# A change to a kernel

A Trainium2 kernel in Tile. Each change is traced through the code before it is run; then its result is given, and at the end why.

## The inputs

From the reference program:

~~~python
D_MODEL = 4096
BATCH = 1
SEQ = 256
DEPTH = 1
HD_A = 64
H_A = D_MODEL // 128
H_KV = H_A // 8
GROUP = H_A // H_KV
WIDTH_A = H_A * HD_A
WINDOW = 128
BLK = WINDOW
H_B = D_MODEL // 256
DK = 128
DV = 128
WIDTH_B = H_B * DV
CONV_K = 4
CHUNK = 64
C_CONV = 2 * H_B * DK + H_B * DV
EPS = 1e-6
SPLIT_SIZES = (WIDTH_A, H_KV * HD_A, H_KV * HD_A, WIDTH_A, C_CONV, WIDTH_B, H_B, H_B, D_MODEL, D_MODEL)
N_IN = 2 * WIDTH_A + 2 * H_KV * HD_A + C_CONV + WIDTH_B + 2 * H_B + 2 * D_MODEL
kernel_name = 'hybrid_swa_sink_alibi_gated_deltanet_gated_merge'
_drawn_inputs = setup_inputs
def setup_inputs(seed: int = 0) -> dict:
    key = jax.random.key(seed)
    ks = jax.random.split(key, 13)
    f32 = jnp.float32
    x = jax.random.normal(ks[0], (BATCH, SEQ, D_MODEL), f32)
    pre_norm_g = 1.0 + 0.02 * jax.random.normal(ks[1], (DEPTH, D_MODEL), f32)
    w_in = jax.random.normal(ks[2], (DEPTH, D_MODEL, N_IN), f32) * (D_MODEL ** -0.5)
    sinks = jax.random.normal(ks[3], (DEPTH, H_A), f32)
    conv_w = jax.random.normal(ks[4], (DEPTH, CONV_K, C_CONV), f32) * (CONV_K ** -0.5)
    a_log = jnp.log(jax.random.uniform(ks[5], (DEPTH, H_B), f32, 1.0, 16.0))
    dt = jnp.exp(jax.random.uniform(ks[6], (DEPTH, H_B), f32, math.log(1e-3), math.log(1e-1)))
    dt_bias = dt + jnp.log(-jnp.expm1(-dt))
    gdn_norm_g = 1.0 + 0.02 * jax.random.normal(ks[7], (DEPTH, DV), f32)
    w_pa = jax.random.normal(ks[8], (DEPTH, WIDTH_A, D_MODEL), f32) * (WIDTH_A ** -0.5)
    w_pb = jax.random.normal(ks[9], (DEPTH, WIDTH_B, D_MODEL), f32) * (WIDTH_B ** -0.5)
    w_o = jax.random.normal(ks[10], (DEPTH, D_MODEL, D_MODEL), f32) * (D_MODEL ** -0.5)
    post_norm_g = 1.0 + 0.02 * jax.random.normal(ks[11], (DEPTH, D_MODEL), f32)
    return {'x': x, 'pre_norm_g': pre_norm_g, 'w_in': w_in, 'sinks': sinks, 'conv_w': conv_w,
            'a_log': a_log, 'dt_bias': dt_bias, 'gdn_norm_g': gdn_norm_g, 'w_pa': w_pa,
            'w_pb': w_pb, 'w_o': w_o, 'post_norm_g': post_norm_g}
def setup_inputs(seed=0):
    import zlib
    import numpy as np
    out = dict(_drawn_inputs(seed))
    spreads = {}
    factors = {}
    for name, (base, spread) in spreads.items():
        noise = np.random.default_rng([zlib.crc32(name.encode()), seed]).standard_normal(out[name].shape)
        drawn = base * np.exp(spread * noise) if base else spread * noise
        out[name] = jnp.asarray(drawn.astype(out[name].dtype))
    for name, factor in factors.items():
        out[name] = (out[name] * factor).astype(out[name].dtype)
    return out
~~~

## The kernel

This version passes the check below.

~~~python
from contextlib import ExitStack
import concourse.bass as bass
import concourse.tile as tile
from concourse import mybir
from concourse.masks import make_identity
from concourse._compat import with_exitstack
F32 = mybir.dt.float32
F32R = mybir.dt.float32r
AF = mybir.ActivationFunctionType
ALU = mybir.AluOpType
AX = mybir.AxisListType
PSUM = bass.MemoryType.PSUM
P = 128
T = 256
D = 4096
KT = D // P
WIDTH = 2048
KTB = WIDTH // P
H_A = 32
HD = 64
H_B = 16
EPS = 1e-6
NEG = -1e30
WARM = 8
PACED = 4
STEP = 1.5
STEP_UNITS = (6, 14)
HELD = 8
OFF_QA = 0
OFF_KVA = 2048
OFF_ZA = 2560
OFF_QB = 4608
OFF_KB = 6656
OFF_VB = 8704
OFF_ZB = 10752
OFF_BA = 12800
OFF_GA = 12832
OFF_GB = 16928
def last(ap, n):
    return ap.unsqueeze(2).broadcast_to([ap.shape[0], ap.shape[1], n])
def mid(ap, n):
    return ap.unsqueeze(1).broadcast_to([ap.shape[0], n, ap.shape[1]])
@with_exitstack
def tile_hybrid_mixer(
    ctx: ExitStack,
    tc: tile.TileContext,
    x: bass.AP,
    xT: bass.AP,
    pre_g: bass.AP,
    w_in: bass.AP,
    sinks: bass.AP,
    conv_w: bass.AP,
    a_log: bass.AP,
    dt_bias: bass.AP,
    gdn_g: bass.AP,
    w_pa: bass.AP,
    w_pb: bass.AP,
    w_o: bass.AP,
    post_g: bass.AP,
    out: bass.AP,
):
    nc = tc.nc
    V, S, G, PE = nc.vector, nc.scalar, nc.gpsimd, nc.tensor
    cp = ctx.enter_context(tc.tile_pool(name="consts", bufs=1, side="left"))
    wp = ctx.enter_context(tc.tile_pool(name="weights", bufs=3, side="left"))
    ev = ctx.enter_context(tc.tile_pool(name="evac", bufs=4, side="left"))
    mp = ctx.enter_context(tc.tile_pool(name="psmain", bufs=5, space=PSUM))
    sp = ctx.enter_context(tc.tile_pool(name="psside", bufs=3, space=PSUM))
    dp = ctx.enter_context(tc.tile_pool(name="scratch", bufs=1, space=bass.MemoryType.DRAM))
    hpool = tc.tile_pool(name="hpool", bufs=1, side="right")
    hp = hpool.__enter__()
    hT = hp.tile([P, KT, 512], F32R, name="hT")
    gbpool = tc.tile_pool(name="gbpool", bufs=1, side="right")
    gbp = gbpool.__enter__()
    gb = gbp.tile([P, KTB, T], F32, name="gb")
    ident = cp.tile([P, P], F32, name="ident")
    make_identity(nc, ident)
    ones = cp.tile([P, P], F32, name="ones")
    G.memset(ones, 1.0)
    sgt = cp.tile([P, P], F32, name="sgt")
    G.affine_select(out=sgt, in_=ones, pattern=[[-1, P]], compare_op=ALU.is_gt, fill=0.0, base=0, channel_multiplier=1)
    triu = cp.tile([P, P], F32, name="triu")
    G.affine_select(out=triu, in_=ones, pattern=[[1, P]], compare_op=ALU.is_ge, fill=0.0, base=0, channel_multiplier=-1)
    xinit = cp.tile([P, 256], F32, name="xinit")
    G.memset(xinit, 0.0)
    for m in range(4):
        G.memset(xinit[32 * m:32 * m + 32, 8 * m:256:33], 1.0)
    dm = cp.tile([P, 3, P], F32, name="dm")
    G.iota(dm[:, 1], pattern=[[1, P]], base=0, channel_multiplier=-1, allow_small_or_imprecise_dtypes=True)
    G.affine_select(out=dm[:, 0], in_=dm[:, 1], pattern=[[-1, P]], compare_op=ALU.is_ge, fill=NEG, base=0, channel_multiplier=1)
    G.affine_select(out=dm[:, 2], in_=dm[:, 1], pattern=[[-1, P]], compare_op=ALU.is_ge, fill=NEG, base=0, channel_multiplier=1)
    G.iota(dm[:, 1], pattern=[[1, P]], base=-P, channel_multiplier=-1, allow_small_or_imprecise_dtypes=True)
    G.affine_select(out=dm[:, 1], in_=dm[:, 1], pattern=[[1, P]], compare_op=ALU.is_gt, fill=NEG, base=0, channel_multiplier=-1)
    R = cp.tile([P, T], F32, name="R")
    rstd = cp.tile([P, 2], F32, name="rstd")
    cw = cp.tile([P, 192], F32, name="cw")
    beta = cp.tile([P, 2, H_B], F32, name="beta")
    gl = cp.tile([P, 2, H_B], F32, name="gl")
    egc = cp.tile([P, H_B], F32, name="egc")
    negc = cp.tile([P, H_B], F32, name="negc")
    etail = cp.tile([P, H_B], F32, name="etail")
    gdg = cp.tile([P, 1], F32, name="gdg")
    sink = cp.tile([P, H_A], F32, name="sink")
    pgT = cp.tile([P, KT], F32, name="pgT")
    ghi = cp.tile([P, 2, H_B], F32R, name="ghi")
    glo = cp.tile([P, 2, H_B], F32R, name="glo")
    sgr = cp.tile([P, P], F32R, name="sgr")
    first_act = S.copy(sgr, sgt).ins
    mhalf = cp.tile([P, 8], F32, name="mhalf")
    G.memset(mhalf, -0.5)
    phalf = cp.tile([P, 8], F32, name="phalf")
    G.memset(phalf, 0.5)
    chains = []
    def spawn(chain):
        n = next(chain, None)
        if n is not None:
            chains.append([chain, n - 1])
    def advance(entry):
        if entry[1] > 0:
            entry[1] -= 1
            return True
        n = next(entry[0], None)
        if n is None:
            return False
        entry[1] = n - 1
        return True
    def tick():
        for entry in list(chains):
            if not advance(entry):
                chains.remove(entry)
    def drain():
        while chains:
            tick()
    def urgent(level):
        return tc.high_priority(offset=1000000 * level)
    newest = {}
    unit = [0]
    def split(raw, extra=False):
        if extra:
            both = wp.tile([P, 4, 512], F32R, name="both", tag="raw")
            hi, lo = both[:, 0:2], both[:, 2:4]
        else:
            hi = wp.tile([P, 2, 512], F32R, name="hi")
            lo = wp.tile([P, 2, 512], F32R, name="lo")
        with urgent(2):
            newest["hi"] = S.copy(hi, raw).ins
            newest["lo"] = V.tensor_tensor(lo, raw, hi.bitcast(F32), op=ALU.subtract).ins
        return hi, lo
    def split_first(raw, kt):
        hi = wp.tile([P, 2, 512], F32R, name="hi")
        lo = wp.tile([P, 2, 512], F32R, name="lo")
        with urgent(2):
            for i in range(2):
                x_part(0, kt + i)
                with tc.issue_after(lead[0]):
                    lead[0] = S.copy(hi[:, i], raw[:, i]).ins
                with tc.issue_after(lead[1]):
                    lead[1] = V.tensor_tensor(lo[:, i], raw[:, i], hi[:, i].bitcast(F32), op=ALU.subtract).ins
        return hi, lo
    def load(w, k4, cols, pieces=1):
        raw = wp.tile([P, 4, 512], F32, name="raw")
        src = w[k4 * 512:(k4 + 1) * 512, cols].rearrange("(k p) n -> p k n", p=P)
        n = 4 // pieces
        for i in range(pieces):
            newest["load"] = nc.sync.dma_start(raw[:, i * n:i * n + n], src[:, i * n:i * n + n]).ins
            if pieces == 4 and i == 0:
                x_half(1)
        return raw
    def gemm(w, col0, mov, nkt, first=False):
        ps = [mp.tile([P, 512], F32, name="mm") for _ in range(4)]
        for k4 in range(nkt // 4):
            raw = load(w, k4, slice(col0, col0 + 512), (4, 2)[k4] if first and k4 < 2 else 1)
            if first:
                x_load(k4 + 1)
            if first and k4 == 0:
                parts = [split_first(raw[:, 2 * u:2 * u + 2], 2 * u) for u in range(2)]
            for u in range(2):
                if first and k4 == 0:
                    hi, lo = parts[u]
                elif first and k4 < PACED:
                    i = 4 * k4 + 2 * u - 3
                    with tc.issue_after(x_ins[i][0]), tc.issue_after(x_ins[i][1]):
                        hi, lo = split(raw[:, 2 * u:2 * u + 2])
                else:
                    hi, lo = split(raw[:, 2 * u:2 * u + 2])
                order = [(nt, kk) for nt in range(4) for kk in range(2)]
                if first and k4 == 0:
                    order = [(nt, kk) for kk in range(2) for nt in range(4)]
                for nt, kk in order:
                    c = slice(nt * P, nt * P + P)
                    kt = 4 * k4 + 2 * u + kk
                    m = mov(kt)
                    if kt == nkt - 1:
                        PE.matmul(ps[nt][:, T:512], lo[:, kk, c], m[:, 0:T], start=False, stop=False, skip_group_check=True)
                        PE.matmul(ps[nt], hi[:, kk, c], m, start=False, stop=True, skip_group_check=True)
                    elif first and kt == 0 and nt == 0:
                        with tc.issue_after(newest["warm"]):
                            PE.matmul(ps[nt], hi[:, kk, c], m, start=True, stop=False, skip_group_check=True)
                            newest["product"] = PE.matmul(ps[nt][:, T:512], lo[:, kk, c], m[:, 0:T], start=False, stop=False, skip_group_check=True).ins
                    else:
                        PE.matmul(ps[nt], hi[:, kk, c], m, start=(kt == 0), stop=False, skip_group_check=True)
                        newest["product"] = PE.matmul(ps[nt][:, T:512], lo[:, kk, c], m[:, 0:T], start=False, stop=False, skip_group_check=True).ins
                unit[0] = 2 * k4 + u
                tick()
        return ps
    def fold(dst, ps):
        with urgent(1):
            cr = ev.tile([P, T], F32, name="cr")
            S.copy(cr, ps[:, T:512])
            if dst is None:
                V.tensor_tensor(cr, ps[:, 0:T], cr, op=ALU.add)
            else:
                S.copy(dst, ps[:, 0:T])
                V.tensor_tensor(dst, dst, cr, op=ALU.add)
        return cr
    def scale_tokens(ap):
        V.tensor_tensor(ap, ap, mid(R, ap.shape[1]), op=ALU.mult)
    def movh(kt):
        return hT[:, kt]
    wpool = tc.tile_pool(name="delta", bufs=1, side="right")
    ws = wpool.__enter__()
    def side(shape=(4, P)):
        t = sp.tile([P, 512], F32, name="sd")
        return t.rearrange("p (a b) -> p a b", a=shape[0])
    gbf = gb.rearrange("p a b -> p (a b)")
    bar = gbf[:, 0:1024].rearrange("p (a b) -> p a b", a=KT)
    bt = gbf[0:64, 1024:1536]
    bah = []
    al = ws.tile([P, H_B], F32, name="al")
    db = ws.tile([P, H_B], F32, name="db")
    xtags = ["kT", "c4", "c4", "qT", "vn", "w", "o", "B"]
    xt = {}
    def x_load(p):
        if p > 7:
            return
        xt[p] = ws.tile([P, 4, T], F32, name=f"xt{p}", tag=xtags[p], bufs=2 if xtags[p] == "c4" else 1)
        if p:
            nc.sync.dma_start(xt[p], xT[:, 4 * p:4 * p + 4])
        else:
            x_half(0)
    def x_half(j):
        nc.sync.dma_start(xt[0][:, 2 * j:2 * j + 2], xT[:, 2 * j:2 * j + 2])
    def x_part(p, j):
        kt = 4 * p + j
        with urgent(2), ExitStack() as es:
            for l in lead:
                es.enter_context(tc.issue_after(l))
            ih = S.mul(hT[:, kt, 0:T], xt[p][:, j], pgT[:, kt:kt + 1]).ins
            il = V.scalar_tensor_tensor(hT[:, kt, T:512], xt[p][:, j], pgT[:, kt:kt + 1], hT[:, kt, 0:T].bitcast(F32), op0=ALU.mult, op1=ALU.subtract).ins
        if p:
            x_ins.append((ih, il))
        else:
            lead[:] = [ih, il]
    lead = []
    x_ins = []
    xsum = ws.tile([P, 4, T], F32, name="xsum", tag="blx")
    def x_squares(p):
        if p == 0:
            sq = xsum
        else:
            sq = ws.tile([P, 4, T], F32, name="sq", tag="sg")
        with tc.issue_after(x_ins[-1][0]):
            S.activation(sq, xt[p], AF.Square)
        if p:
            with tc.issue_after(x_ins[-1][1]):
                V.tensor_tensor(xsum, xsum, sq, op=ALU.add)
    def row_scale():
        ms = ws.tile([P, 2], F32, name="ms")
        xs1 = ws.tile([P, T], F32, name="xs")
        V.tensor_reduce(xs1, xsum.rearrange("p a t -> p t a"), axis=AX.X, op=ALU.add)
        pt = sp.tile([P, 512], F32, name="sd")
        for c in range(2):
            PE.matmul(pt[:, c:c + 1], xs1[:, c * P:(c + 1) * P], ones[:, 0:1], start=True, stop=True)
        V.tensor_scalar(ms, pt[:, 0:2], 1.0 / D, EPS, op0=ALU.mult, op1=ALU.add)
        G.tensor_tensor(rstd, ms, mhalf[:, 0:2], op=ALU.pow)
        pt = sp.tile([P, 512], F32, name="sd")
        for c in range(2):
            rb = ws.tile([P, P], F32, name="rb", bufs=2)
            V.tensor_scalar(rb, ones, rstd[:, c:c + 1], None, op0=ALU.mult)
            PE.matmul(pt[:, c * P:(c + 1) * P], rb, ident, start=True, stop=True)
        V.tensor_copy(R, pt[:, 0:T])
    warm = sp.tile([P, 512], F32, name="sd")
    def start_chain():
        x_load(0)
        nc.scalar.dma_start(pgT, pre_g)
        with urgent(3):
            for i in range(WARM):
                t = PE.matmul(warm[:, 0:P], ident, ident, start=True, stop=True)
        newest["warm"] = t.ins
        lead[:] = [first_act]
        yield 1
        for p in range(1, 8):
            lead[:] = [newest["product"]] if p < PACED else []
            x_part(p, 0)
            x_part(p, 1)
            yield 1
            lead[:] = [newest["product"]] if p < PACED else []
            x_part(p, 2)
            x_part(p, 3)
            if p >= 3:
                x_squares(p - 3)
            if p < 7:
                yield 1
        for p in range(5, 8):
            x_squares(p)
        yield 1
        with tc.issue_after(newest["load"]):
            nc.sync.dma_start(bar, w_in[:, OFF_BA:OFF_BA + 32].rearrange("(k p) n -> p k n", p=P))
            nc.sync.dma_start(cw, conv_w)
            nc.sync.dma_start(al, a_log[0, :].partition_broadcast(P))
            nc.sync.dma_start(db, dt_bias[0, :].partition_broadcast(P))
            nc.sync.dma_start(sink, sinks[0, :].partition_broadcast(P))
            nc.sync.dma_start(gdg, gdn_g)
        row_scale()
        yield 2
        for i in range(2):
            b = ws.tile([P, 16, 64], F32R, name=f"bah{i}", tag=("dec", "blx")[i])
            with tc.issue_after(newest["lo"]), tc.issue_after(newest["hi"]):
                S.copy(b[:, :, 0:32], bar[:, 16 * i:16 * i + 16])
                V.tensor_tensor(b[:, :, 32:64], bar[:, 16 * i:16 * i + 16], b[:, :, 0:32].bitcast(F32), op=ALU.subtract)
            bah.append(b)
        yield 1
        ps = sp.tile([P, 512], F32, name="sd")
        for kt in range(KT):
            PE.matmul(ps[0:64], bah[kt // 16][:, kt % 16], hT[:, kt], start=(kt == 0), stop=(kt == KT - 1))
        S.copy(bt, ps[0:64])
        yield 2
        pt = sp.tile([P, 512], F32, name="sd")
        for c in range(4):
            PE.transpose(pt[:, c * 64:(c + 1) * 64], bt[:, c * P:(c + 1) * P], ident[0:64, 0:64])
        ab4 = ws.tile([P, 4, 64], F32, name="pr")
        V.tensor_copy(ab4.rearrange("p a b -> p (a b)"), pt[:, 0:256])
        ab = ws.tile([P, 2, 32], F32, name="ab")
        V.tensor_tensor(ab, ab4[:, 2:4, 0:32], ab4[:, 0:2, 32:64], op=ALU.add)
        V.tensor_tensor(ab, ab, ab4[:, 2:4, 32:64], op=ALU.add)
        V.tensor_tensor(ab, ab, ab4[:, 0:2, 0:32], op=ALU.add)
        V.tensor_tensor(ab, ab, last(rstd, 32), op=ALU.mult)
        S.activation(beta, ab[:, :, 0:16], AF.Sigmoid)
        z = ws.tile([P, 2, H_B], F32, name="z")
        V.tensor_tensor(z, ab[:, :, 16:32], mid(db, 2), op=ALU.add)
        e = ws.tile([P, 2, H_B], F32, name="e")
        V.scalar_tensor_tensor(e, z, -1.0, z, op0=ALU.mult, op1=ALU.min)
        S.activation(e, e, AF.Exp)
        S.activation(al, al, AF.Exp)
        t = ws.tile([P, 2, H_B], F32, name="t")
        V.tensor_scalar(t, e, 2.0, None, op0=ALU.add)
        V.reciprocal(t, t)
        V.tensor_tensor(t, t, e, op=ALU.mult)
        t2 = ws.tile([P, 2, H_B], F32, name="t2")
        V.tensor_tensor(t2, t, t, op=ALU.mult)
        acc = ws.tile([P, 2, H_B], F32, name="acc")
        V.tensor_scalar(acc, t2, 2.0 / 17, 2.0 / 15, op0=ALU.mult, op1=ALU.add)
        for n in (13, 11, 9, 7, 5, 3, 1):
            V.tensor_tensor(acc, acc, t2, op=ALU.mult)
            V.tensor_scalar(acc, acc, 2.0 / n, None, op0=ALU.add)
        V.tensor_tensor(acc, acc, t, op=ALU.mult)
        V.scalar_tensor_tensor(acc, z, 0.0, acc, op0=ALU.max, op1=ALU.add)
        V.scalar_tensor_tensor(gl, acc, -1.0, mid(al, 2), op0=ALU.mult, op1=ALU.mult)
        V.tensor_copy(ghi, gl)
        V.tensor_tensor(glo, gl, ghi.bitcast(F32), op=ALU.subtract)
        yield 11
        pt = sp.tile([P, 512], F32, name="sd")
        PE.matmul(pt[:, 0:H_B], triu, gl[:, 1], start=True, stop=True)
        PE.matmul(pt[:, H_B:2 * H_B], sgt, gl[:, 0], start=True, stop=True)
        S.activation(egc, pt[:, 0:H_B], AF.Exp)
        S.activation(etail, pt[:, H_B:2 * H_B], AF.Exp)
        V.tensor_scalar(negc, egc, -1.0, None, op0=ALU.mult)
    cin = ws.tile([P, 4, 260], F32, name="cin")
    V.memset(cin[:, :, 0:4], 0.0)
    xd = ws.tile([P, 2, 4, P], F32, name="xd")
    G.memset(xd, 0.0)
    def conv_silu(ps, tbase, dst):
        for nt in range(4):
            fold(cin[:, nt, 4:260], ps[nt])
        scale_tokens(cin[:, :, 4:260])
        for nt in range(4):
            for j in range(4):
                w = cw[:, j * 48 + tbase + nt:j * 48 + tbase + nt + 1]
                src = cin[:, nt, 1 + j:1 + j + T]
                if j == 0:
                    S.mul(dst[:, nt], src, w)
                else:
                    V.scalar_tensor_tensor(dst[:, nt], src, w, dst[:, nt], op0=ALU.mult, op1=ALU.add)
        sg = ws.tile([P, 4, T], F32, name="sg")
        S.activation(sg, dst, AF.Sigmoid)
        V.tensor_tensor(dst, dst, sg, op=ALU.mult)
    def gate_silu(ps, dst, pool):
        for nt in range(4):
            fold(dst[:, nt], ps[nt])
        scale_tokens(dst)
        sg = pool.tile([P, 4, T], F32, name="sg")
        S.activation(sg, dst, AF.Sigmoid)
        V.tensor_tensor(dst, dst, sg, op=ALU.mult)
    def keys_chain(st, ps):
        h0 = st["h0"]
        kT = ws.tile([P, 4, T], F32, name="kT")
        st["kT"] = kT
        conv_silu(ps, 16 + h0, kT)
        yield 4 if h0 else 8
        dec = ws.tile([P, 2, 4, P], F32, name="dec")
        st["dec"] = dec
        for ch in range(2):
            gms = []
            for part in (ghi, glo):
                gm = ws.tile([P, 4, P], F32R, name="gm", tag="mt", bufs=2)
                V.tensor_tensor(gm, mid(triu, 4), last(part[:, ch, h0:h0 + 4].bitcast(F32), P), op=ALU.mult)
                gms.append(gm.rearrange("p a b -> p (a b)"))
            yield 2
            pt = sp.tile([P, 512], F32, name="sd")
            PE.matmul(pt, sgr, gms[0], start=True, stop=False)
            PE.matmul(pt, sgr, gms[1], start=False, stop=True)
            S.activation(dec[:, ch], pt.rearrange("p (a b) -> p a b", a=4), AF.Exp)
            G.affine_select(out=dec[:, ch], in_=dec[:, ch], pattern=[[0, 4], [1, P]], compare_op=ALU.is_ge, fill=0.0, base=0, channel_multiplier=-1)
        yield 1
        B = ws.tile([P, 2, 4, P], F32, name="B")
        k2 = ws.tile([P, 2, 4], F32, name="k2")
        brk = ws.tile([P, 2, 4], F32, name="brk")
        nk = ws.tile([P, 2, 4], F32, name="nk")
        st["brk"], st["nk"] = brk, nk
        for ch in range(2):
            cs = slice(ch * P, ch * P + P)
            pt = side()
            for h in range(4):
                PE.matmul(pt[:, h], kT[:, h, cs], kT[:, h, cs], start=True, stop=True)
            jk = ws.tile([P, 4, P], F32, name="jk")
            for h in range(4):
                V.scalar_tensor_tensor(jk[:, h], pt[:, h], 1.0, ident, op0=ALU.mult, op1=ALU.mult, accum_out=k2[:, ch, h:h + 1])
            V.tensor_scalar(k2[:, ch], k2[:, ch], EPS, None, op0=ALU.add)
            V.reciprocal(brk[:, ch], k2[:, ch])
            V.tensor_tensor(brk[:, ch], brk[:, ch], beta[:, ch, h0:h0 + 4], op=ALU.mult)
            for h in range(4):
                V.scalar_tensor_tensor(B[:, ch, h], pt[:, h], brk[:, ch, h:h + 1], dec[:, ch, h], op0=ALU.mult, op1=ALU.mult)
            yield 1
        G.tensor_tensor(nk.rearrange("p a b -> p (a b)"), k2.rearrange("p a b -> p (a b)"), phalf, op=ALU.pow)
        d1 = dp.tile([4, 8, 32, 32], F32, name="d1", bufs=2)
        Bv = B.rearrange("p a b c -> p (a b) c")
        for j in range(4):
            js = slice(32 * j, 32 * j + 32)
            nc.sync.dma_start(d1[j].rearrange("n a b -> a n b"), Bv[js, :, js])
        bl = ws.tile([P, 1024], F32, name="blx")
        for m in range(4):
            nc.sync.dma_start(bl[32 * m:32 * m + 32], d1.rearrange("j n a b -> (j n) (a b)"))
        yield 2
        V.memset(bl[:, 0:1024:33], -1.0)
        bl3 = bl.rearrange("p (a b) -> p b a", b=32)
        xs = ws.tile([P, 256], F32, name="xs")
        V.tensor_copy(xs, xinit)
        xs3 = xs.rearrange("p (a b) -> p a b", b=32)
        spent = 0.0
        for i in range(1, 32):
            pr = ws.tile([P, 8, 32], F32, name="pr")
            with tc.issue_after(newest["lo"]):
                V.tensor_tensor(pr[:, :, 0:i + 1], xs3[:, :, 0:i + 1], mid(bl3[:, i, 0:i + 1], 8), op=ALU.mult)
                V.tensor_reduce(xs3[:, :, i], pr[:, :, 0:i + 1], axis=AX.X, op=ALU.add, negate=True)
            spent += 0.38 + 0.017 * i
            if spent > STEP:
                spent = 0.0
                yield 1
                while not STEP_UNITS[0] <= unit[0] <= STEP_UNITS[1]:
                    yield 1
        d2 = dp.tile([4, 8, 32, 32], F32, name="d2", bufs=2)
        d2f = d2.rearrange("j n a b -> (j n) (a b)")
        for m in range(4):
            nc.sync.dma_start(d2f[:, 256 * m:256 * m + 256], xs[32 * m:32 * m + 32])
        xdv = xd.rearrange("p a b c -> p (a b) c")
        for j in range(4):
            js = slice(32 * j, 32 * j + 32)
            nc.sync.dma_start(xdv[js, :, js], d2[j].rearrange("n a b -> a n b"))
        for j in range(4):
            G.memset(Bv[32 * j:32 * j + 32, :, 0:32 * j + 32], 0.0)
        yield 3
        X = ws.tile([P, 2, 4, P], F32, name="blx")
        st["X"] = X
        mt, cur, yd = [], [], []
        for ch in range(2):
            y = ws.tile([P, 4, P], F32, name="yd", tag="mt", bufs=2)
            V.transpose(y.rearrange("p a b -> p (a b)"), xd[:, ch].rearrange("p a b -> p (a b)"))
            yd.append(y)
        yield 5
        for ch in range(2):
            pt = side()
            for h in range(4):
                PE.matmul(pt[:, h, 0:96], B[:, ch, h], yd[ch][:, h, 0:96], start=True, stop=True)
            m = ws.tile([P, 4, P], F32, name="mt", bufs=2)
            S.copy(m[:, :, 0:96], pt[:, :, 0:96])
            S.copy(X[:, ch], xd[:, ch])
            mt.append(m)
            cur.append(xd[:, ch])
        yield 2
        vv = ws.tile([P, 2, 4, P], F32, name="vv", tag="o")
        for r in range(3):
            k, n = (P, 96, 64)[r], 96 - 32 * r
            cs = slice(P - n, P)
            for ch in range(2):
                pt = side()
                for h in range(4):
                    PE.matmul(pt[0:n, h, cs], mt[ch][0:k, h, 0:n], cur[ch][0:k, h, cs], start=True, stop=True)
                if r < 2:
                    cur[ch] = vv[:, ch]
                    S.copy(vv[0:n, ch, :, cs], pt[0:n, :, cs])
                Xs = X[0:n, ch, :, cs]
                V.tensor_tensor(Xs, Xs, pt[0:n, :, cs], op=ALU.add if r == 1 else ALU.subtract)
            yield 2
        st["X ready"] = True
    def values_chain(st, ps):
        h0, kT = st["h0"], st["kT"]
        vT = ws.tile([P, 4, T], F32, name="c4", bufs=2)
        conv_silu(ps, 32 + h0, vT)
        yield 9
        nk, brk = st["nk"], st["brk"]
        vn = ws.tile([P, 2, 4, P], F32, name="vn")
        for ch in range(2):
            pt = side()
            for h in range(4):
                PE.transpose(pt[:, h], vT[:, h, ch * P:ch * P + P], ident)
            V.tensor_tensor(vn[:, ch], pt, last(nk[:, ch], P), op=ALU.mult)
        kk = ws.tile([P, 4, P], F32, name="kt", tag="jk")
        pt = side()
        for h in range(4):
            PE.transpose(pt[:, h], kT[:, h, 0:P], ident)
        V.tensor_tensor(kk, pt, last(etail[:, h0:h0 + 4], P), op=ALU.mult)
        yield 2
        while "X ready" not in st:
            yield 1
        X = st["X"]
        w = ws.tile([P, 2, 4, P], F32, name="w")
        pt = side()
        for h in range(4):
            PE.matmul(pt[:, h], X[:, 0, h], vn[:, 0, h], start=True, stop=True)
        V.tensor_tensor(w[:, 0], pt, last(brk[:, 0], P), op=ALU.mult)
        yield 2
        s1 = ws.tile([P, 4, P], F32, name="st")
        pt = side()
        for h in range(4):
            PE.matmul(pt[:, h], kk[:, h], w[:, 0, h], start=True, stop=True)
        S.copy(s1, pt)
        yield 2
        pt = side()
        for h in range(4):
            PE.matmul(pt[:, h], kT[:, h, P:T], s1[:, h], start=True, stop=True)
        for h in range(4):
            V.scalar_tensor_tensor(vn[:, 1, h], pt[:, h], negc[:, h0 + h:h0 + h + 1], vn[:, 1, h], op0=ALU.mult, op1=ALU.add)
        yield 2
        pt = side()
        for h in range(4):
            PE.matmul(pt[:, h], X[:, 1, h], vn[:, 1, h], start=True, stop=True)
        V.tensor_tensor(w[:, 1], pt, last(brk[:, 1], P), op=ALU.mult)
        st["w"], st["s1"] = w, s1
        yield 1
        st["w ready"] = True
    def queries_chain(st, ps):
        h0, kT, dec = st["h0"], st["kT"], st["dec"]
        qT = ws.tile([P, 4, T], F32, name="qT")
        conv_silu(ps, h0, qT)
        yield 7
        q2 = ws.tile([P, 2, 4], F32, name="q2")
        for ch in range(2):
            cs = slice(ch * P, ch * P + P)
            pt = side()
            for h in range(4):
                PE.transpose(pt[:, h], qT[:, h, cs], ident)
            jk = ws.tile([P, 4, P], F32, name="jk")
            for h in range(4):
                S.activation(jk[:, h], pt[:, h], AF.Square, accum_out=q2[:, ch, h:h + 1])
            pt = side()
            for h in range(4):
                PE.matmul(pt[:, h], kT[:, h, cs], qT[:, h, cs], start=True, stop=True)
            V.tensor_tensor(dec[:, ch], dec[:, ch], pt, op=ALU.mult)
            yield 1
        yield 1
        while "w ready" not in st:
            yield 1
        w, s1 = st["w"], st["s1"]
        o = ws.tile([P, 2, 4, P], F32, name="o")
        st["o"] = o
        o2 = ws.tile([P, 2, 4], F32, name="o2")
        f = ws.tile([P, 2, 4], F32, name="f")
        for ch in range(2):
            if ch == 1:
                pq = side()
                for h in range(4):
                    PE.matmul(pq[:, h], qT[:, h, P:T], s1[:, h], start=True, stop=True)
                V.tensor_tensor(o[:, 1], pq, last(egc[:, h0:h0 + 4], P), op=ALU.mult)
            pt = side()
            for h in range(4):
                PE.matmul(pt[:, h], dec[:, ch, h], w[:, ch, h], start=True, stop=True)
            if ch == 0:
                S.copy(o[:, 0], pt)
            else:
                V.tensor_tensor(o[:, 1], o[:, 1], pt, op=ALU.add)
            jk = ws.tile([P, 4, P], F32, name="jk")
            for h in range(4):
                S.activation(jk[:, h], o[:, ch, h], AF.Square, accum_out=o2[:, ch, h:h + 1])
            yield 1
        V.tensor_scalar(q2, q2, P * EPS, P * EPS * EPS, op0=ALU.mult, op1=ALU.add)
        V.scalar_tensor_tensor(o2, o2, 1.0 / P, q2, op0=ALU.mult, op1=ALU.add)
        G.tensor_tensor(f.rearrange("p a b -> p (a b)"), o2.rearrange("p a b -> p (a b)"), mhalf, op=ALU.pow)
        for ch in range(2):
            V.tensor_tensor(o[:, ch], o[:, ch], last(f[:, ch], P), op=ALU.mult)
        yield 3
        st["o ready"] = True
    def output_chain(st, ps):
        h0 = st["h0"]
        gz = ws.tile([P, 4, T], F32, name="c4", bufs=2)
        gate_silu(ps, gz, ws)
        yield 3
        while "o ready" not in st:
            yield 1
        o = st["o"]
        for hh in range(2):
            pt = side((2, T))
            for h in range(2):
                for ch in range(2):
                    PE.transpose(pt[:, h, ch * P:ch * P + P], o[:, ch, 2 * hh + h], ident)
            s = slice(2 * hh, 2 * hh + 2)
            V.scalar_tensor_tensor(gb[:, h0 + 2 * hh:h0 + 2 * hh + 2], pt, gdg, gz[:, s], op0=ALU.mult, op1=ALU.mult)
    spawn(start_chain())
    for gi in range(4):
        st = {"h0": 4 * gi}
        for chain, off in ((keys_chain, OFF_KB), (values_chain, OFF_VB), (queries_chain, OFF_QB), (output_chain, OFF_ZB)):
            ps = gemm(w_in, off + 512 * gi, movh, KT, first=(gi == 0 and off == OFF_KB))
            spawn(chain(st, ps))
    def split_gated(src, dst):
        for k in range(0, KTB, 4):
            S.copy(dst[:, k:k + 4, 0:T], src[:, k:k + 4])
            V.tensor_tensor(dst[:, k:k + 4, T:512], src[:, k:k + 4], dst[:, k:k + 4, 0:T].bitcast(F32), op=ALU.subtract)
    def gate(ps, dst):
        for nt in range(4):
            fold(dst[:, nt], ps[nt])
        scale_tokens(dst)
        S.activation(dst, dst, AF.Sigmoid)
    ps = gemm(w_in, OFF_GB, movh, KT)
    drain()
    wpool.__exit__(None, None, None)
    mpool = tc.tile_pool(name="mpool", bufs=1, side="left")
    mm_ = mpool.__enter__()
    m = [mm_.tile([P, 4, T], F32, name=f"m{c}") for c in range(8)]
    gate(ps, m[0])
    gspool = tc.tile_pool(name="gbsplit", bufs=1, side="right")
    gsp = gspool.__enter__()
    gbs = gsp.tile([P, KTB, 512], F32R, name="gbs")
    split_gated(gb, gbs)
    for c in range(1, 8):
        gate(gemm(w_in, OFF_GB + 512 * c, movh, KT), m[c])
    for c in range(8):
        ps = gemm(w_pb, 512 * c, lambda kt: gbs[:, kt], KTB)
        for nt in range(4):
            y = fold(None, ps[nt])
            with urgent(1):
                V.tensor_tensor(m[c][:, nt], m[c][:, nt], y, op=ALU.mult)
    gspool.__exit__(None, None, None)
    gbpool.__exit__(None, None, None)
    gapool = tc.tile_pool(name="gapool", bufs=1, side="right")
    gap = gapool.__enter__()
    ga = gap.tile([P, KTB, T], F32, name="ga")
    apool = tc.tile_pool(name="attn", bufs=1, side="right")
    ap = apool.__enter__()
    kv = ap.tile([P, 4, T], F32, name="kv")
    kx = ap.tile([P, 2, T], F32, name="kx")
    vt = ap.tile([P, 2, T], F32, name="vt")
    def kv_chain(ps):
        for nt in range(4):
            fold(kv[:, nt], ps[nt])
        scale_tokens(kv)
        nc.sync.dma_start(kx[0:64], kv[64:128, 0:2])
        nc.sync.dma_start(kx[64:128], kv[0:64, 0:2])
        yield 3
        pt = side((2, T))
        for c in range(2):
            for t in range(2):
                PE.transpose(pt[:, c, t * P:t * P + P], kv[:, 2 + t, c * P:c * P + P], ident)
        S.copy(vt, pt)
    def za_chain(st, ps):
        gz = ap.tile([P, 4, T], F32, name="gz")
        st["gz"] = gz
        gate_silu(ps, gz, ap)
        yield 1
    def qa_chain(st, ps):
        q = ap.tile([P, 4, T], F32, name="q")
        for nt in range(4):
            fold(q[:, nt], ps[nt])
        scale_tokens(q)
        yield 2
        st["q"] = q
        for nt in range(4):
            spawn(heads_chain(st, nt))
            yield 3
    def heads_chain(st, nt):
        g, q, gz = st["g"], st["q"], st["gz"]
        hs = slice(8 * g + 2 * nt, 8 * g + 2 * nt + 2)
        s = ap.tile([P, 2, 384], F32, name="s", bufs=2)
        pts = [sp.tile([P, 512], F32, name="sd") for _ in range(2)]
        for qs, ds, n in ((slice(0, P), slice(0, P), P), (slice(P, T), slice(P, 384), T)):
            for par in range(2):
                rows = slice(64 * par, 64 * par + 64)
                ks = (kv if par == g % 2 else kx)[rows, g // 2]
                PE.matmul(pts[par][:, ds], q[rows, nt, qs], ks[:, 0:n], start=True, stop=True)
        for par in range(2):
            slope = 2.0 ** (-8.0 * (8 * g + 2 * nt + par + 1) / H_A)
            V.scalar_tensor_tensor(s[:, par], dm.rearrange("p a b -> p (a b)"), 8.0 * slope, pts[par][:, 0:384], op0=ALU.mult, op1=ALU.add)
        nm = ap.tile([P, 2, 2], F32, name="nm", bufs=2)
        sm = ap.tile([P, 2, 2], F32, name="sm", bufs=2)
        es = ap.tile([P, 2, 2], F32, name="es", bufs=2)
        V.tensor_reduce(nm[:, 0], s[:, :, 0:P], axis=AX.X, op=ALU.max)
        V.tensor_reduce(nm[:, 1], s[:, :, P:384], axis=AX.X, op=ALU.max)
        V.scalar_tensor_tensor(nm, nm, HD ** -0.5, mid(sink[:, hs], 2), op0=ALU.mult, op1=ALU.max)
        V.tensor_scalar(nm, nm, -1.0, None, op0=ALU.mult)
        V.tensor_tensor(es, nm, mid(sink[:, hs], 2), op=ALU.add)
        S.activation(es, es, AF.Exp)
        for par in range(2):
            for b, cs in ((0, slice(0, P)), (1, slice(P, 384))):
                S.activation(s[:, par, cs], s[:, par, cs], AF.Exp, bias=nm[:, b, par:par + 1], scale=HD ** -0.5, accum_out=sm[:, b, par:par + 1])
        V.tensor_tensor(sm, sm, es, op=ALU.add)
        V.reciprocal(sm, sm)
        V.tensor_tensor(s[:, :, 0:P], s[:, :, 0:P], last(sm[:, 0], P), op=ALU.mult)
        V.tensor_tensor(s[:, :, P:384], s[:, :, P:384], last(sm[:, 1], T), op=ALU.mult)
        yield 5
        pT = []
        for par in range(2):
            pt = sp.tile([P, 512], F32, name="sd")
            for j in range(3):
                PE.transpose(pt[:, j * P:j * P + P], s[:, par, j * P:j * P + P], ident)
            t = ap.tile([P, 384], F32, name="pT", bufs=2)
            S.copy(t, pt[:, 0:384])
            pT.append(t)
        yield 2
        po = sp.tile([P, 512], F32, name="sd")
        vg = slice(64 * g, 64 * g + 64)
        for kb, ps_, qs in ((0, slice(0, T), slice(0, T)), (1, slice(T, 384), slice(P, T))):
            for par in range(2):
                rows = slice(64 * par, 64 * par + 64)
                PE.matmul(po[rows, qs], vt[:, kb, vg], pT[par][:, ps_], start=(kb == 0), stop=(kb == 1), skip_group_check=True)
        V.tensor_tensor(ga[:, 4 * g + nt], po[:, 0:T], gz[:, nt], op=ALU.mult)
        yield 1
    spawn(kv_chain(gemm(w_in, OFF_KVA, movh, KT)))
    for g in range(4):
        st = {"g": g}
        spawn(za_chain(st, gemm(w_in, OFF_ZA + 512 * g, movh, KT)))
        spawn(qa_chain(st, gemm(w_in, OFF_QA + 512 * g, movh, KT)))
    ps = gemm(w_in, OFF_GA, movh, KT)
    drain()
    apool.__exit__(None, None, None)
    aspool = tc.tile_pool(name="gasplit", bufs=1, side="right")
    asp = aspool.__enter__()
    gas = asp.tile([P, KTB, 512], F32R, name="gas")
    sa = [asp.tile([P, 4, T], F32, name="sa")]
    gate(ps, sa[0])
    split_gated(ga, gas)
    for c in range(1, 8):
        sa.append(ga[:, 4 * (c % 4):4 * (c % 4) + 4])
    def merge(c):
        ps = gemm(w_pa, 512 * c, lambda kt: gas[:, kt], KTB)
        for nt in range(4):
            y = fold(None, ps[nt])
            with urgent(1):
                V.tensor_tensor(y, y, sa[c][:, nt], op=ALU.mult)
                V.tensor_tensor(m[c][:, nt], m[c][:, nt], y, op=ALU.add)
    for c in range(1, 8):
        gate(gemm(w_in, OFF_GA + 512 * c, movh, KT), sa[c])
        merge(c - 1)
    merge(7)
    aspool.__exit__(None, None, None)
    gapool.__exit__(None, None, None)
    hpool.__exit__(None, None, None)
    mspool = tc.tile_pool(name="msplit", bufs=1, side="right")
    msp = mspool.__enter__()
    ms = [msp.tile([P, 4, 512], F32R, name=f"ms{c}") for c in range(8)]
    for c in range(8):
        S.copy(ms[c][:, :, 0:T], m[c])
        V.tensor_tensor(ms[c][:, :, T:512], m[c], ms[c][:, :, 0:T].bitcast(F32), op=ALU.subtract)
    mpool.__exit__(None, None, None)
    op_ = ctx.enter_context(tc.tile_pool(name="outp", bufs=1, side="left"))
    u = op_.tile([P, 2, D], F32, name="u")
    xr = op_.tile([P, 2, D], F32, name="xr")
    pg = op_.tile([P, D], F32, name="pg")
    so = op_.tile([P, 2, 9], F32, name="so")
    G.memset(so[:, :, 8:9], EPS)
    def out_mm(ps, t, kt, hi, lo):
        mt = ms[kt // 4][:, kt % 4]
        ts = slice(t * P, t * P + P)
        tl = slice(T + t * P, T + t * P + P)
        PE.matmul(ps[t], mt[:, ts], hi, start=(kt == 0), stop=False)
        PE.matmul(ps[t], mt[:, ts], lo, start=False, stop=False)
        PE.matmul(ps[t], mt[:, tl], hi, start=False, stop=(kt == KT - 1))
    def out_squares(ps, t, ec):
        jk = op_.tile([P, 512], F32, name="jk")
        S.activation(jk, ps[t], AF.Square, scale=D ** -0.5, accum_out=so[:, t, ec:ec + 1])
    def out_scale(ps, t, ec):
        cs = slice(512 * ec, 512 * ec + 512)
        V.tensor_tensor(u[:, t, cs], ps[t], pg[:, cs], op=ALU.mult)
    def finish(ps, t):
        sr = op_.tile([P, 1], F32, name="sr", bufs=2)
        ro = op_.tile([P, 1], F32, name="ro", bufs=2)
        with urgent(2):
            out_squares(ps, t, 7)
            ready = V.tensor_reduce(sr, so[:, t], axis=AX.X, op=ALU.add).ins
            G.tensor_tensor(ro, sr, mhalf[:, 0:1], op=ALU.pow)
            with tc.issue_after(ready):
                out_scale(ps, t, 7)
        for j in range(8):
            cs = slice(512 * j, 512 * j + 512)
            V.scalar_tensor_tensor(u[:, t, cs], u[:, t, cs], ro, xr[:, t, cs], op0=ALU.mult, op1=ALU.add)
            (nc.sync, nc.scalar)[j % 2].dma_start(out[t * P:(t + 1) * P, cs], u[:, t, cs])
    for ec in range(8):
        es_ = slice(512 * ec, 512 * ec + 512)
        ps = [mp.tile([P, 512], F32, name="mm") for _ in range(2)]
        held = []
        for k4 in range(8):
            raw = load(w_o, k4, es_)
            for uu in range(2):
                hi, lo = split(raw[:, 2 * uu:2 * uu + 2], ec == 7 and KT - HELD <= 4 * k4 + 2 * uu < KT - 6)
                for kk in range(2):
                    kt = 4 * k4 + 2 * uu + kk
                    if ec == 7 and kt >= KT - HELD:
                        held.append((kt, hi[:, kk], lo[:, kk]))
                        continue
                    for t in range(2):
                        out_mm(ps, t, kt, hi[:, kk], lo[:, kk])
        if ec == 0:
            nc.sync.dma_start(pg, post_g[0, :].partition_broadcast(P))
        for t in range(2):
            if ec % 4 == 0:
                cs = slice(512 * ec, 512 * ec + 2048)
                nc.sync.dma_start(xr[:, t, cs], x[t * P:(t + 1) * P, cs])
            for args in held:
                out_mm(ps, t, *args)
            if ec == 7:
                finish(ps, t)
            else:
                with urgent(1):
                    out_squares(ps, t, ec)
                    out_scale(ps, t, ec)
    mspool.__exit__(None, None, None)
_SHAPES = {
    "x": (T, D),
    "xT": (P, KT, T),
    "pre_norm_g": (P, KT),
    "w_in": (D, 21024),
    "sinks": (1, H_A),
    "conv_w": (P, 192),
    "a_log": (1, H_B),
    "dt_bias": (1, H_B),
    "gdn_norm_g": (P, 1),
    "w_pa": (WIDTH, D),
    "w_pb": (WIDTH, D),
    "w_o": (D, D),
    "post_norm_g": (1, D),
}
def kernel(**inputs):
    import numpy as _np
    import concourse.bacc as _bacc
    import concourse.tile as _tile
    from concourse import mybir as _mybir
    from concourse.bass_utils import run_bass_kernel_spmd as _run
    nc = _bacc.Bacc("TRN2", target_bir_lowering=False, num_devices=1)
    arrays, args = {}, []
    for name, shape in _SHAPES.items():
        a = _np.asarray(inputs["x" if name == "xT" else name])
        if name == "xT":
            a = a.reshape(T, KT, P).transpose(2, 1, 0)
        if name in ("pre_norm_g", "conv_w"):
            a = a.reshape(shape[::-1]).T
        a = _np.ascontiguousarray(a).reshape(shape)
        arrays[f"in_{name}_dram"] = a
        args.append(nc.dram_tensor(f"in_{name}_dram", a.shape, _mybir.dt.from_np(a.dtype), kind="ExternalInput").ap())
    args.append(nc.dram_tensor("out_0_dram", (T, D), _mybir.dt.float32, kind="ExternalOutput").ap())
    with _tile.TileContext(nc) as tc:
        tile_hybrid_mixer(tc, *args)
    r = _run(nc, [arrays], core_ids=[0])
    return _np.asarray(r.results[0]["out_0_dram"]).reshape(1, T, D)
~~~

## The check

Each version is built for the chip and then run in the instruction-level simulator with its race detector on. The run must end, and the outputs must be finite and agree with the reference within bounds. A version can fail by a data race, a semaphore race, a deadlock, NaN or inf, wrong values, a read of memory that it has not written, or a refusal by the build. The simulator fills memory that was never written with NaN and refuses most reads of bytes that still belong to an earlier tile. Tile gives a tile its slot at its first write; tiles of one tag take their slots in the order in which the code first writes them, while other ready work may be reordered; a deadlock over slots is found when the kernel is built.

## Change 1, to the kernel above

~~~diff
--- before.py
+++ after.py
@@ -268,17 +268,24 @@
         ms = ws.tile([P, 2], F32, name="ms")
         xs1 = ws.tile([P, T], F32, name="xs")
         V.tensor_reduce(xs1, xsum.rearrange("p a t -> p t a"), axis=AX.X, op=ALU.add)
+        yield 1
         pt = sp.tile([P, 512], F32, name="sd")
         for c in range(2):
             PE.matmul(pt[:, c:c + 1], xs1[:, c * P:(c + 1) * P], ones[:, 0:1], start=True, stop=True)
+        yield 1
         V.tensor_scalar(ms, pt[:, 0:2], 1.0 / D, EPS, op0=ALU.mult, op1=ALU.add)
         G.tensor_tensor(rstd, ms, mhalf[:, 0:2], op=ALU.pow)
-        pt = sp.tile([P, 512], F32, name="sd")
+        rbs = []
         for c in range(2):
             rb = ws.tile([P, P], F32, name="rb", bufs=2)
             V.tensor_scalar(rb, ones, rstd[:, c:c + 1], None, op0=ALU.mult)
-            PE.matmul(pt[:, c * P:(c + 1) * P], rb, ident, start=True, stop=True)
+            rbs.append(rb)
+        yield 1
+        pt = sp.tile([P, 512], F32, name="sd")
+        for c in range(2):
+            PE.matmul(pt[:, c * P:(c + 1) * P], rbs[c], ident, start=True, stop=True)
         V.tensor_copy(R, pt[:, 0:T])
+        newest["R"] = True
     warm = sp.tile([P, 512], F32, name="sd")
     def start_chain():
         x_load(0)
@@ -311,8 +318,8 @@
             nc.sync.dma_start(db, dt_bias[0, :].partition_broadcast(P))
             nc.sync.dma_start(sink, sinks[0, :].partition_broadcast(P))
             nc.sync.dma_start(gdg, gdn_g)
-        row_scale()
-        yield 2
+        yield from row_scale()
+        yield 1
         for i in range(2):
             b = ws.tile([P, 16, 64], F32R, name=f"bah{i}", tag=("dec", "blx")[i])
             with tc.issue_after(newest["lo"]), tc.issue_after(newest["hi"]):
@@ -369,9 +376,12 @@
     V.memset(cin[:, :, 0:4], 0.0)
     xd = ws.tile([P, 2, 4, P], F32, name="xd")
     G.memset(xd, 0.0)
-    def conv_silu(ps, tbase, dst):
+    def conv_fold(ps):
         for nt in range(4):
             fold(cin[:, nt, 4:260], ps[nt])
+    def conv_silu(ps, tbase, dst):
+        if ps is not None:
+            conv_fold(ps)
         scale_tokens(cin[:, :, 4:260])
         for nt in range(4):
             for j in range(4):
@@ -395,7 +405,10 @@
         h0 = st["h0"]
         kT = ws.tile([P, 4, T], F32, name="kT")
         st["kT"] = kT
-        conv_silu(ps, 16 + h0, kT)
+        conv_fold(ps)
+        while "R" not in newest:
+            yield 1
+        conv_silu(None, 16 + h0, kT)
         yield 4 if h0 else 8
         dec = ws.tile([P, 2, 4, P], F32, name="dec")
         st["dec"] = dec
~~~

### Trace

**Step 1. The diff, hunk by hunk.**
- Hunk 1: `row_scale` gains three `yield 1` lines and so becomes a generator. The loop that built `rb` and multiplied it at once is split through a list `rbs`. The second `pt` is now requested after the last yield, and `newest["R"] = True` is set at the end. Touched: tags "xs", "ms", "rb" (bufs 2), PSUM tag "sd" (bufs 3), `rstd`, `R`.
- Hunk 2: `start_chain` calls it through `yield from row_scale()`, then `yield 1` where `yield 2` stood.
- Hunk 3: the folds into `cin` move into `conv_fold`. `conv_silu` skips them when `ps is None`.
- Hunk 4: `keys_chain` folds, polls `"R" not in newest`, then calls `conv_silu(None, 16 + h0, kT)`.

**Step 2. Is the generator really driven?** A function with `yield` does nothing when merely called. The only call is `yield from row_scale()`, inside the generator `start_chain`, so its body runs and its `1`s reach `advance`, which stores `n - 1`. `newest` and `R` are closed over; `newest["R"]` is an item assignment, so no local shadows it. The boolean under "R" is never handed to `issue_after`; those sites name "warm", "product", "load", "lo" and "hi".

**Step 3. Tick positions of start_chain.** Each gemm with 32 k-tiles calls `tick()` 16 times. The spawn stops at the first `yield 1`. Ticks 1 and 2 trace p=1, and so on to ticks 11 and 12 for p=6. Tick 13 is the first half of p=7, and tick 14 is the second half plus squares 5 to 7. Tick 15 issues the small DMAs and `V.tensor_reduce(xs1, ...)`. Tick 16 issues the two one-column matmuls. The first gemm ends there and `keys_chain` is spawned. Tick 17: `ms`, `rstd`, both `rb`. Tick 18: matmuls into the second `pt`, the copy to `R`, the flag, then `yield 1`. Tick 19: `bah`. Tick 20: the 32 matmuls and `bt`. Tick 22: `beta`, `gl`, `ghi`, `glo`. Tick 33: `egc`, `etail`, `negc`. By the same count the old code had `bah` at 17, the gates at 20 and `egc` at 31, so this side slides by two ticks.

**Step 4. Can keys_chain read R before it is written?** This matters most, because Tile takes dependencies from trace order. At the spawn after tick 16 only `conv_fold(ps)` is traced, and it never touches `R`. Tick 17: `start_chain` is first in `chains`, the flag is absent, and keys yields. Tick 18: `start_chain` traces `V.tensor_copy(R, pt[:, 0:T])` and sets the flag, then keys passes the loop and traces `scale_tokens(cin...)`. The write precedes the read in the trace; the loop `while "R" not in newest` settles it. The other readers of `R` start with the values chain after tick 32.

**Step 5. Could the poll spin for ever?** It yields on every trip, and ticks 17 and 18 occur within the second gemm. It ends after one further poll.

**Step 6. Does cin survive from the fold to tick 18?** `cin` is one buffer. Its next writer is `conv_silu` of the values chain, spawned after tick 32. For `gi` of 1 to 3 the flag is already set, so fold and scaling follow each other directly as before. The four columns `0:4` keep their `V.memset`, and the folds write `4:260` in full.

**Step 7. Readers of the gate vectors.** Keys traces `conv_silu` at 18 and yields 8, so it resumes at 26. `ghi` and `glo` were traced at 22. Channel 0's `gm` is at 26, channel 1's at 28, and `B`, `brk` and `nk` are created at 31, where `beta` (tick 22) is read. `G.tensor_tensor(nk...)` is at 33. Values is spawned after 32 and yields 9, so it resumes at 41; it fetches `st["nk"]` (set at 31) and reads `etail` (traced at 33). `negc` and `egc` are read later still. The closest of these margins is four ticks.

**Step 8. Does the recurrence shift?** It starts at tick 35, unit 2 of the third gemm, instead of unit 0. The first chunk covers i=1..4 (1.69 > 1.5). Then the gate holds until unit 6 in either version, so chunks from the second on land at the same units: nine at units 6 to 14, and the eleventh at unit 6 of the fourth gemm. Queries resumes at tick 55 and needs `dec`, complete since tick 30, and `kT`. Everything later stands where it stood.

**Step 9. Slots of shared tags.** "sd": the first `pt` is written at 16 and last read at 17; the second is written and read at 18. No other "sd" request is traced between them, and neither release depends on a later tile. "rb": two tiles, two slots, both alive until the matmuls at 18, so both fit. "xs": `xs1` is released by the matmuls at 16, and the next holder appears at 35. "dec": `bah0` is written at 19 and last read at 20, before `dec` at 28. "blx": `xsum` ends at 15, `bah1` ends at 20, `bl` begins at 33. "kT": `xt0` ended with its square, ahead of the new first write at 18. First writes and releases run in code order.

**Step 10. Could the delay of R block the second gemm?** It needs four "mm" slots of five, so three must come from folds of the first gemm. Those folds are traced before it and wait only for products, `cr` slots (4) and `cin`. No gemm operand depends on `R`, so the row-scale matmuls queued among the gemm's own cannot close a cycle. The `bah` copies at tick 19 are ordered after a newer split, whose slots free through those same products; no product waits for `bah`.

**Step 11. Operand legality.** The instructions are the old ones, rearranged. `G.tensor_tensor` reads `ms` and `mhalf`, both SBUF; the Trainium skill's PSUM page bars GpSimd from PSUM, and only VectorE reads `pt` here. `rbs[c]` is a full `[P, P]` tile, written by `V.tensor_scalar` before PE reads it. The `start=True` of the two column groups sharing a bank is harmless: that page says the flag clears bits and not data, and each group is a single matmul. No tile was added, so space does not grow.

**Step 12. Weighing.** No fault was found. The riskiest access is the read of `R` in the first keys convolution, closed by `while "R" not in newest` together with the flag set after the copy. Values are unchanged, since only placement moved. The forecast is a pass, the remaining doubt being scheduler behaviour over slots.

Verdict before the run: it passes the check (chance of passing: 95 in 100).

### Result

The version passed the check. It also gave the right result on a Trainium2 chip.

## Why change 1 passed

A near version read memory that it had not written, or went out of bounds:

~~~text
RuntimeError: Attempt to read data for sbuf tensor R_109 (id: 14) accessed memory that's uninitialized
~~~

From that version to this one:

~~~diff
--- before.py
+++ after.py
@@ -286,4 +286,5 @@
             PE.matmul(pt[:, c * P:(c + 1) * P], rbs[c], ident, start=True, stop=True)
         V.tensor_copy(R, pt[:, 0:T])
+        newest["R"] = True
     warm = sp.tile([P, 512], F32, name="sd")
     def start_chain():
@@ -376,7 +377,10 @@
     xd = ws.tile([P, 2, 4, P], F32, name="xd")
     G.memset(xd, 0.0)
-    def conv_silu(ps, tbase, dst):
+    def conv_fold(ps):
         for nt in range(4):
             fold(cin[:, nt, 4:260], ps[nt])
+    def conv_silu(ps, tbase, dst):
+        if ps is not None:
+            conv_fold(ps)
         scale_tokens(cin[:, :, 4:260])
         for nt in range(4):
@@ -402,5 +406,8 @@
         kT = ws.tile([P, 4, T], F32, name="kT")
         st["kT"] = kT
-        conv_silu(ps, 16 + h0, kT)
+        conv_fold(ps)
+        while "R" not in newest:
+            yield 1
+        conv_silu(None, 16 + h0, kT)
         yield 4 if h0 else 8
         dec = ws.tile([P, 2, 4, P], F32, name="dec")
~~~

The most fragile place is the first read of `R`. Change 1 spreads `row_scale` over ticks, so `V.tensor_copy(R, pt[:, 0:T])` is traced at tick 18. `keys_chain` is spawned after tick 16, when the first gemm ends. Tile derives dependencies from the order in which instructions are traced, so a read traced before the write has nothing to wait for.

`while "R" not in newest`, with `newest["R"] = True` set after the copy, holds back `scale_tokens(cin[:, :, 4:260])`. At the spawn only `conv_fold(ps)` is traced; at tick 17 the chain yields; at tick 18 `start_chain`, first in `chains`, traces the copy and sets the flag before the keys chain passes.

The near version lacks flag and loop and calls `conv_silu(ps, 16 + h0, kT)` at the spawn. Its multiplication by `R` is traced two ticks before the copy, and the simulator reports `R_109` as uninitialized. The rule comes from the language's access tracking; the message confirms the unwritten read. In the kernel before change 1, the whole of `row_scale()` was traced at tick 15, ahead of the spawn, which protected the same read.

The trace in hindsight. Step 4 decided it: it places the write of `R` at tick 18, the spawn after tick 16, and closes the early read with the polling loop. The near version's message shows that this was the real risk. Recounted ticks hold: `bah` at 19, gates at 22, `egc` at 33, keys resuming at 26, recurrence at 35, eleven chunks with nine of them at units 6 to 14.



The pass settles the doubt left in step 12 about slots for the simulator's build, and step 10's deadlock question with it. The separate chip run gave the right result. Which wait the scheduler emitted for `R` is not printed.

To carry over. When straight-line setup code is turned into a generator with yields, count the tick at which each shared tile is now written and compare it with the tick at which every other chain first traces a read of it. A Python flag polled by the reader keeps the order if it is set after the write is traced.
